# A change to a kernel

A Trainium2 kernel in raw Bass. Each change is traced through the code before it is run; then its result is given, and at the end why.

## The inputs

From the reference program:

~~~python
D_MODEL = 1024
BATCH = 1
SEQ = 256
DEPTH = 1
DEC_BATCH = 1
DEC_SEQ = 1024
PAST_LEN = 512
GRID_W = 64
MLA_HEADS = 8
MLA_NOPE = 64
MLA_ROPE = 32
MLA_V = 64
Q_LORA = 768
KV_LORA = 256
ROPE_BASE = 10000.0
Q_BLOCK = 128
HG_HEADS = 4
HG_DK = 128
HG_DV = 128
HG_CHUNK = 32
N_EXPERTS = 16
EC_FACTOR = 2
D_EXPERT = 1024
ALPHA = (2 * DEPTH) ** 0.25
BETA = (8 * DEPTH) ** -0.25
EPS = 1e-6
IN_WIDTHS = (Q_LORA, KV_LORA, MLA_ROPE, HG_HEADS * HG_DK, HG_HEADS * HG_DK, HG_HEADS * HG_DK,
             HG_HEADS * HG_DV, HG_HEADS * HG_DV, D_MODEL, D_MODEL)
IN_W = sum(IN_WIDTHS)
kernel_name = 'hybrid_mla_hgrn2_ec_flow_step'
~~~

The reference program's inputs, by name, type and shape:

~~~text
x_prompt: float32 [1, 256, 1024]
x_sample: float32 [1, 1024, 1024]
c: float32 [1, 1024]
cache_ckv: float32 [1, 1, 512, 256]
cache_kpe: float32 [1, 1, 512, 32]
state_hgrn: float32 [1, 1, 2, 4, 128, 128]
c_ctx: float32 [1024]
w_ada: float32 [1, 1024, 6144]
b_ada: float32 [1, 6144]
w_in: float32 [1, 1024, 5664]
mla_q_norm: float32 [1, 768]
mla_w_uq: float32 [1, 768, 768]
mla_kv_norm: float32 [1, 256]
mla_w_ukv: float32 [1, 256, 1024]
mla_w_o: float32 [1, 512, 1024]
hgrn_gamma: float32 [2, 2, 512]
hgrn_norm: float32 [1, 128]
hgrn_w_o: float32 [1, 512, 1024]
w_out: float32 [1, 1024, 1024]
ln1_g: float32 [1, 1024]
ln1_b: float32 [1, 1024]
moe_w_router: float32 [1, 1024, 16]
moe_w1: float32 [1, 16, 1024, 1024]
moe_w3: float32 [1, 16, 1024, 1024]
moe_w2: float32 [1, 16, 1024, 1024]
ln2_g: float32 [1, 1024]
ln2_b: float32 [1, 1024]
~~~

## The kernel

This version passes the check below. Parts that the changes do not touch are left out, as marked.

~~~python
import concourse.bass as bass
from concourse import mybir
from contextlib import ExitStack
P = 128
D = 1024
DK = D // P
LAT, CTX, PAST = 1024, 256, 512
TOK = LAT + CTX
KEYS = LAT + PAST + CTX
BLK = TOK // P
LBLK, PBLK = LAT // P, PAST // P
HEADS, NOPE, ROPE, VD = 8, 64, 32, 64
QKD = NOPE + ROPE
QL, KVL = 768, 256
QT_, KT_ = QL // P, KVL // P
# ... lines 16 to 19 left out
CAPL, CAPC = 2 * LAT // EXPERTS, 2 * CTX // EXPERTS
CAP = CAPL + CAPC
# ... lines 22 to 25 left out
UNIT = 256
# ... lines 27 to 31 left out
TCH = [(0, 512), (512, 512), (1024, 256)]
# ... lines 33 to 36 left out
        self.eng, self.sem, self.n, self.reg, self.per = eng, sem, 0, None, 0
    def link(self, ins):
        ins.then_inc(self.sem, 1)
        self.n += 1
        self.eng.wait_ge(self.sem, self.n if self.reg is None else self.reg * self.per + self.n)
    def enter(self, reg, per, first=0):
        self.n -= first * per
        self.reg, self.per, self.at = reg, per, self.n
# ... lines 45 to 47 left out
def flow_step(nc, x_prompt, x_sample, c, cache_ckv, cache_kpe, state_hgrn, c_ctx, w_ada, b_ada, w_in,
# ... lines 49 to 54 left out
    with ctx:
        def sem(name):
            return ctx.enter_context(nc.semaphore(name))
        WORDS = 53184
        arena = ctx.enter_context(nc.sbuf_tensor("arena", [P, WORDS], F32))
        ps = ctx.enter_context(nc.psum_tensor("ps", [P, 8, 512], F32))
# ... lines 61 to 63 left out
        def at(off, *dims):
            size = 1
            for d in dims:
                size *= d
            assert off + size <= WORDS, (off, dims)
            v = arena[:, off:off + size]
            if len(dims) == 2:
                v = v.rearrange("p (a b) -> p a b", b=dims[1])
            if len(dims) == 3:
                v = v.rearrange("p (a b c) -> p a b c", b=dims[1], c=dims[2])
            return v
        K0 = 50000
        ident, ones = at(K0, P), at(K0 + 128, P)
# ... lines 77 to 81 left out
        eps = at(K0 + 744, 1)
        small = at(K0 + 752, 48)
        rope_t = at(K0 + 816, 2, LAT)
        assert K0 + 816 + 2 * LAT <= WORDS
        hT = at(0, DK, TOK)
        xin = [at((10240 if b < 5 else 30464) + 1024 * b, D) for b in range(BLK)]
        cache_t, ckpe_t = at(15360, PBLK, KVL), at(16384, PBLK, QKD)
        kpc, nck, nkp = at(16768, CTX), at(17024, 2, KVL), at(17536, 2, QKD)
        vrow = at(17728, P)
        arow1 = at(17856, 512)
        cq = [at(10240 + TOK * n if n < 4 else 20480 + TOK * (n - 4), TOK) for n in range(QT_)]
        ring = [at(23040 + 2048 * s, DK, UNIT) for s in range(4)]
        prob = [at(23040 + 1536 * s, 1536) for s in range(2)]
        probT = [at(26112 + 1536 * s, 12, P) for s in range(2)]
        ckn = at(31232, KT_, KEYS)
        wkpe = at(34816, DK, QKD)
# ... lines 98 to 109 stand in the diff
        hq, hgate = at(25600, TOK), at(26880, TOK)
        kd, bd, ed, ke = ([at(28160 + 5120 * d + 1280 * n, TOK) for d in range(2)] for n in range(4))
        vh, vx = at(38400, BLK, P), at(39680, BLK, CPB, P)
# ... lines 113 to 116 left out
        reset = at(47872, TOK)
        dec = at(49152, 2, TOK // CHUNK)
        oh = at(10240, HG * TOK)
        gw = [at(20480 + 3072 * s, 24, P) for s in range(2)]
        mt = at(26624, DK * TOK)
# ... lines 122 to 133 left out
        HALFL = LAT // 2
# ... lines 135 to 153 left out
        ring_in = [sem(f"ring_in{s}") for s in range(4)]
# ... lines 155 to 158 left out
        xt_done, h_dve, h_act = sem("x_transposed"), sem("h_by_dve"), sem("h_by_act")
        dve_chain, act_chain, pool_chain = sem("dve_chain"), sem("act_chain"), sem("pool_chain")
        pr_mm, pr_dve, pr_act, ssq_mm, rs_read = (sem(n) for n in (
            "proj_matmuls", "proj_by_dve", "proj_squared", "ssq_matmuls", "ssq_read"))
        rs_rd = sem("rstd_ready")
        wkpe_in, cache_in, wukv_in = sem("wkpe_in"), sem("cache_in"), sem("wukv_in")
# ... lines 165 to 171 stand in the diff
        au_in, au_mm, au_ev, ar_out = [sem(f"ada_in{n}") for n in range(4)], sem("ada_matmuls"), sem("ada_copied"), sem("ada_rows_stored")
        vo_rd = sem("values_ones")
        br_in, g2_in = sem("ada_bias_in"), sem("g2_rows_in")
# ... lines 175 to 210 left out
        def chunk(t, n):
            return t[:, TCH[n][0]:TCH[n][0] + TCH[n][1]]
        W_IN = w_in[0].rearrange("(k p) n -> p k n", p=P)
        W_ADA = w_ada[0].rearrange("(k p) n -> p k n", p=P)
        W_UQ = w_uq[0].rearrange("(k p) n -> p k n", p=P)
        W_UKV = w_ukv[0].rearrange("(k p) n -> p k n", p=P)
        HCOLS = (O_HI, O_HF, O_HB, O_HG, O_HQ)
# ... lines 218 to 233 stand in the diff
        M0 = [sum(NCH[:r]) for r in range(QB + 1)]
        CPH = M0[QB]
        HALF = CPH // 2
# ... lines 237 to 240 left out
        def after_loop_wait(eng):
            eng.sem_inc(passed, 1)
        @block.sync
        def _(sp):
            for r, n, src in ((R_BADA, 48, b_ada.rearrange("a (r p) -> (a r) p", p=P)),
# ... lines 246 to 251 left out
                sp.dma_start(vrow[r:r + n, :], src).then_inc(vec_in, 16)
            sp.dma_start(ident, tables[:, 0:P]).then_inc(tab_in, 16)
            sp.dma_start(masks, tables[:, P:3 * P].rearrange("p (a b) -> p a b", b=P)).then_inc(tab_in, 16)
            sp.dma_start(rope_t[NOPE:QKD, :, :], rope).then_inc(tab_in, 16)
            sp.dma_start(rope_t[QKD:P, 0, :], rope[:, 1, :]).then_inc(tab_in, 16)
            def token_rows(b, lat, con):
                return lat[0, b * P:(b + 1) * P, :] if b < LBLK else con[0, (b - LBLK) * P:(b - LBLK + 1) * P, :]
            for s in range(4):
                sp.dma_start(ring[s], W_ADA[:, :, s * UNIT:(s + 1) * UNIT]).then_inc(ring_in[s], 16)
            for s in range(4):
                sp.wait_ge(unit_used, s + 1)
                sp.dma_start(ring[s], W_ADA[:, :, (s + 4) * UNIT:(s + 5) * UNIT]).then_inc(ring_in[s], 16)
            for b in range(BLK):
                sp.dma_start(xin[b], token_rows(b, x_sample, x_prompt)).then_inc(tokens_in_sem(b), 16)
            sp.dma_start(wkpe, W_IN[:, :, O_KPE - NOPE:O_KPE + ROPE]).then_inc(wkpe_in, 16)
            for s in (3, 0, 1, 2):
                sp.wait_ge(unit_used, s + 5)
                sp.dma_start(ring[s], W_IN[:, :, s * UNIT:(s + 1) * UNIT]).then_inc(ring_in[s], 16)
            sp.dma_start(cache_t, cache_ckv[0, 0].rearrange("(b p) f -> p b f", p=P)).then_inc(cache_in, 16)
            sp.wait_ge(memsets, 4)
            sp.dma_start(ckpe_t[:, :, NOPE:QKD],
# ... lines 273 to 281 stand in the diff
                for a in range(4):
                    sp.dma_start(aslot[a], W_ADA[:, :, bass.ds((16 + 4 * h + a) * P, P)]).then_inc(au_in[a], 16)
                sp.dma_start(brow[0:1, :], b_ada[:, bass.ds((16 + 4 * h) * P, 512)]).then_inc(br_in, 16)
# ... lines 285 to 288 left out
            sp.wait_ge(ex_dve, 4)
            sp.dma_start(new_ckv[0, 0].rearrange("(b p) f -> p b f", p=P), nck).then_inc(outs, 16)
            sp.wait_ge(ex_dve, 5)
            sp.dma_start(new_kpe[0, 0].rearrange("(b p) f -> p b f", p=P),
                         nkp[:, :, NOPE:QKD]).then_inc(outs, 16)
            sp.sem_inc(ar_out, 16)
            def ada_rows_out(h):
                sp.wait_ge(au_ev, h + 1)
                for g in range(2):
                    sp.dma_start(mod_rows[bass.ds(g * 48 + 16 + 4 * h, 4), :], arow[g:g + 97:32, :]).then_inc(ar_out, 16)
            def next_head(h):
# ... lines 300 to 306 stand in the diff
                next_head(2 * i + 1)
                pair_weights(i + 1)
            next_head(HEADS - 2)
            ada_rows_out(HEADS - 1)
            sp.sem_inc(fin_out, 16)
            sp.wait_ge(o_ev, QB * HEADS + 1)
            for n, col in enumerate(HCOLS):
                sp.dma_start(hw[n], W_IN[:, :, col:col + P]).then_inc(hw_in[n], 16)
            sp.dma_start(st0, state_hgrn[0, 0, :, 0].rearrange("d k v -> k d v")).then_inc(st_in, 16)
            with sp.Fori(1, HG) as h:
                for n, col in enumerate(HCOLS):
                    sp.wait_ge(hp_mm, 15 * h - 12 + 3 * n)
                    sp.dma_start(hw[n], W_IN[:, :, bass.ds(col + h * P, P)]).then_inc(hw_in[n], 16)
                sp.wait_ge(s_init, 2 * h)
                sp.dma_start(st0, state_hgrn[0, 0, :, bass.ds(h, 1)].rearrange("d a k v -> k d (a v)"))\
                    .then_inc(st_in, 16)
                sp.wait_ge(fin_rd, 2 * h)
                sp.dma_start(new_state[0, 0, :, bass.ds(h - 1, 1)].rearrange("d a k v -> k d (a v)"), fin)\
# ... lines 325 to 327 left out
            def merge_weights(s, col):
                sp.dma_start(gw[s][:, 0:8, :], W_IN[:, :, bass.ds(O_GA + col, P)]).then_inc(gw_in[s], 16)
                sp.dma_start(gw[s][:, 8:16, :], W_IN[:, :, bass.ds(O_GB + col, P)]).then_inc(gw_in[s], 16)
                sp.dma_start(gw[s][:, 16:20, :], W_OM[:, :, bass.ds(col, P)]).then_inc(gw_in[s], 16)
                sp.dma_start(gw[s][:, 20:24, :], W_OH[:, :, bass.ds(col, P)]).then_inc(gw_in[s], 16)
# ... lines 333 to 357 left out
            W = [w1, w3]
# ... lines 359 to 379 left out
            with sp.Fori(1, EXPERTS) as e:
                for n in range(8):
                    if n % 2 == 0:
                        sp.wait_ge(up_mm, 8 * e + n - 6)
                    src = W[n % 2][0, bass.ds(e, 1)].rearrange("a (k p) n -> p (a k) n", p=P)
                    sp.dma_start(wslot[n], src[:, :, (n // 2) * UNIT:(n // 2 + 1) * UNIT]).then_inc(w_in_sem[n // 2], 16)
                for n in range(4):
                    sp.wait_ge(dn_mm, 8 * e + 2 * n - 6)
                    src = w2[0, bass.ds(e, 1)].rearrange("a (k p) n -> p (a k) n", p=P)
                    sp.dma_start(wslot[8 + n], src[:, :, n * UNIT:(n + 1) * UNIT]).then_inc(w_in_sem[4 + n], 16)
# ... lines 390 to 399 left out
        def _(pe):
# ... lines 401 to 404 left out
            for half in range(2):
                for a in range(4):
                    pe.wait_ge(ring_in[a], 16 * half + 16)
                    for k in range(DK):
                        last = pe.matmul(ps[32 * a:32 * a + 2, 1, half * UNIT:(half + 1) * UNIT], scond[:, k, :],
                                         ring[a][:, k, :], start=(k == 0), stop=(k == DK - 1))
# ... lines 411 to 415 left out
            for b in range(BLK):
                pe.wait_ge(tokens_in_sem(b), 16)
                for half in range(2):
                    bank = 1 + 2 * (b % 2) + half
                    if b >= 2:
                        pe.wait_ge(h_act if half else h_dve, b - 1)
                    for q in range(4):
                        k = half * 4 + q
# ... lines 424 to 464 stand in the diff
                for b in range(PBLK):
                    last = pe.transpose(ps[:, (NPR + j) % 5, b * P:(b + 1) * P],
                                        cache_t[:, b, j * P:(j + 1) * P], ident)
                last.then_inc(ex_mm, 1)
            pr_free(pe, NPR + 2)
# ... lines 470 to 476 stand in the diff
                    last = pe.transpose(ps[:, (NPR + 3) % 5, b * KVL + k * P:b * KVL + (k + 1) * P],
                                        ckn[:, k, LAT + PAST + b * P:LAT + PAST + (b + 1) * P], ident)
            last.then_inc(ex_mm, 1)
            pr_free(pe, NPR + 4)
            for b in range(2):
                last = pe.transpose(ps[:, (NPR + 4) % 5, b * QKD:(b + 1) * QKD],
# ... lines 483 to 498 stand in the diff
                    for a in range(4):
                        pe.wait_ge(au_in[a], 16 * h + 16)
                    pe.wait_ge(br_in, 16 * h + 16)
# ... lines 502 to 505 left out
                    for a in range(4):
                        last = pe.matmul(ps[32 * a:32 * a + 2, 5, 0:P], ones[0:1, 0:2],
                                         brow[0:1, a * P:(a + 1) * P], start=False, stop=True)
                    last.then_inc(au_mm, 1)
                    pe.wait_ge(wsw_rd, h + 1)
                    for n in range(3):
# ... lines 512 to 541 stand in the diff
                        pe.wait_ge(p_rd, CPH * h + m + 1)
                        pe.wait_ge(pt_act if m % 2 else pt_dve, HALF * h + m // 2 + 1)
# ... lines 544 to 546 left out
                        last.then_inc(t_mm, 1)
                    def weighted(r, c):
# ... lines 549 to 555 stand in the diff
                        for q in range(n):
                            vb = 4 * c + q if n == 4 else LBLK + PBLK + q
# ... lines 558 to 579 left out
            pe.sem_inc(oo_mm, 2)
            with pe.Fori(0, HG) as h:
                pe.wait_ge(hw_in[0], HW0 + 16 * h + 16)
                for n in range(3):
                    for b in range(4 * n, min(4 * n + 4, BLK)):
                        for k in range(DK):
                            last = pe.matmul(ps[:, n, (b % 4) * P:(b % 4 + 1) * P], hT[:, k, b * P:(b + 1) * P],
# ... lines 587 to 646 left out
            with pe.Fori(0, DK // 2) as i:
                for s in range(2):
                    pe.wait_ge(gw_in[s], GW0 + 64 * i + 64)
                    for n in range(3):
                        u = 3 * s + n
                        bank = 4 * (u % 2)
# ... lines 653 to 715 left out
            def tokens_transposed(e):
                pe.wait_ge(xg_in, 32 * e + 32)
                for k in range(DK):
                    bank, c = 4 + k // 3, (k % 3) * CAP
# ... lines 720 to 724 left out
            def expert(e, more):
# ... lines 726 to 728 left out
                for f in range(DK):
                    bank, c = 2 * (f % 2), (f % 2) * P
# ... lines 731 to 773 left out
        def _(dve):
# ... lines 775 to 784 left out
            ch.link(dve.reciprocal(lb, t[:, 3]))
            ch.link(dve.tensor_scalar(oml, lb, -1.0, 1.0, ALU.mult, ALU.add))
# ... lines 787 to 793 left out
            for q in range(4):
                lo = 8 * (q // 2) + q % 2
                src = ps[:, 0, q * P:(q + 1) * P].rearrange("p (a r) -> p a r", r=32)
                for g in range(2):
                    ch.link(dve.tensor_tensor(modv[:, g, lo:lo + 7:2], src[:, :, g],
                                              vcol[:, R_BADA + lo:R_BADA + lo + 7:2], ALU.add))
            dve.tensor_scalar_add(modv[:, :, 8:16], modv[:, :, 8:16], 1.0).then_inc(mod_rd, 1)
            dve.wait_ge(mod_rd, 1)
            for b in range(BLK):
                gr = 0 if b < LBLK else 1
                dve.wait_ge(xt_done, 2 * b + 1)
                for q in range(4):
                    last = dve.tensor_scalar(hT[:, q, b * P:(b + 1) * P],
                                             ps[:, 1 + 2 * (b % 2), q * P:(q + 1) * P],
# ... lines 808 to 881 stand in the diff
                        w = 512 if NCH[r] == 3 else CTX
                        o = 8 * (r % 2) + (c if NCH[r] == 3 else 3)
# ... lines 884 to 900 left out
                    for r in range(QB):
# ... lines 902 to 915 left out
                        dve.tensor_tensor(om[vo:vo + VD, bass.ds(i * TOK + ORDER[r] * P, P)],
                                          ps[vo:vo + VD, 5, 0:P], rin[vo:vo + VD, :], ALU.mult).then_inc(o_ev, 1)
            ch.leave(HEADS // 2)
            dve.sem_inc(am_rd, 2)
            dve.sem_inc(u_free, 2)
            dve.sem_inc(tail_rd, 1)
            with dve.Fori(0, HG) as h:
# ... lines 923 to 949 left out
                def add_backward(s):
                    b = SEQ[s][1]
                    dve.wait_ge(oo_mm, NS * h + s + 3)
                    dst = oh[:, bass.ds(h * TOK + b * P, P)]
# ... lines 954 to 994 left out
                dst = oh[:, bass.ds(h * TOK, TOK)]
# ... lines 996 to 1003 left out
            with dve.Fori(0, DK // 2) as i:
                ch.enter(i, 12)
                for s in range(2):
                    for n in range(3):
                        u = 3 * s + n
                        w, bank = TCH[n][1], 4 * (u % 2)
# ... lines 1010 to 1095 left out
            def expert(e, more):
# ... lines 1097 to 1111 left out
                for d in range(1, DK, 2):
# ... lines 1113 to 1117 left out
                    if d % 4 == 1 and d > 1 or d == DK - 1:
                        half = 0 if d < DK - 1 else 1
                        dve.wait_ge(yb_mm, 2 * e + half + 1)
                        dve.tensor_scalar(yl[:, half * 512:(half + 1) * 512], ps[:, 4 + half, :],
                                          gate_s[:, 0:1], None, ALU.mult).then_inc(yl_rd, 1)
            dve.sem_inc(hid_ev, 2)
            dve.sem_inc(yt_dve, 1)
            dve.sem_inc(yl_rd, 1)
# ... lines 1126 to 1138 left out
            def scales(b):
                o = 18 * b
                dve.wait_ge(sd_rd, BLK + b + 1)
                ch.link(dve.reciprocal(st8[:, o + 15:o + 16], st8[:, o + 14:o + 15]))
                dve.scalar_tensor_tensor(st8[:, o + 16:o + 17], st8[:, o + 12:o + 13], -1.0,
                                         st8[:, o + 15:o + 16], op0=ALU.mult, op1=ALU.mult).then_inc(nm_rd, 1)
            dve.wait_ge(ln2_in, 32)
            stats(0)
            for b in range(BLK):
# ... lines 1148 to 1151 left out
                dve.tensor_tensor(zt8[b], zt8[b], ln2gb, ALU.mult).then_inc(zg_rd, 1)
        @block.scalar
        def _(act):
# ... lines 1155 to 1161 left out
            for b in range(BLK):
                gr = 0 if b < LBLK else 1
                act.wait_ge(xt_done, 2 * b + 2)
                for q in range(4):
                    k = 4 + q
                    last = act.activation(hT[:, k, b * P:(b + 1) * P],
                                          ps[:, 2 + 2 * (b % 2), q * P:(q + 1) * P], ACT.Identity,
# ... lines 1169 to 1191 stand in the diff
                for n in range(4):
                    act.wait_ge(v_mm, 4 * i + n + 1)
                    w = 4 if n < 3 else 2
                    for s in range(2):
# ... lines 1196 to 1201 stand in the diff
                    act.wait_ge(ar_out, 32 * h + 16)
# ... lines 1203 to 1211 stand in the diff
                        for c in range(NCH[r]):
                            w = 512 if NCH[r] == 3 else CTX
                            act.activation(prob[r % 2][:, c * 512:c * 512 + w], ps[:, (M0[r] + c) % 5, 0:w],
                                           ACT.Exp, bias=att[:, o + 4:o + 5], scale=SCALE).then_inc(p_rd, 1)
                    probs(0)
                    for r in range(QB):
                        for c in range(NCH[r]):
                            m = M0[r] + c
                            if m % 2:
                                act.wait_ge(t_mm, CPH * h + m + 1)
                                w = 4 if NCH[r] == 3 else 2
                                act.activation(probT[r % 2][:, 4 * c:4 * c + w, :].rearrange("p a b -> p (a b)"),
                                               ps[:, 7, 0:w * P], ACT.Copy).then_inc(pt_act, 1)
                        if r + 1 < QB:
                            probs(r + 1)
            act.sem_inc(ket_rd, 2)
            act.sem_inc(hs_read, 3)
            with act.Fori(0, HG) as h:
                def proj(m, dst, func):
                    for n in range(3):
                        act.wait_ge(hp_mm, 15 * h + 3 * m + n + 1)
                        act.activation(chunk(dst, n), ps[:, 3 * (m % 2) + n, 0:TCH[n][1]], func).then_inc(hp_act, 1)
                def decays(d):
                    act.wait_ge(cs_rd, 2 * h + d + 1)
                    act.activation(ed[d], bd[d], ACT.Exp).then_inc(e_rd, 1)
                    act.activation(bd[d], bd[d], ACT.Exp, scale=-1.0).then_inc(e_rd, 1)
                def log_f(d):
                    act.wait_ge(hp_act, 15 * h + 6 + 3 * d)
                    act.activation(bd[d], kd[d], ACT.Ln, bias=lb[:, d, bass.ds(h, 1)],
                                   scale=oml[:, d, bass.ds(h, 1)]).then_inc(ln_rd, 1)
                proj(0, vh.rearrange("p b v -> p (b v)"), ACT.Copy)
# ... lines 1243 to 1251 left out
                def keys_out(s):
# ... lines 1253 to 1255 left out
                    act.activation(ket[s % 2], ps[:, 6 + s % 2, 0:P], ACT.Copy).then_inc(ket_rd, 1)
# ... lines 1257 to 1269 left out
                for n in range(3):
                    act.wait_ge(hss_mm, 3 * h + n + 1)
                    act.activation(chunk(bd[1], n), ps[:, (6, 7, 5)[n], 0:TCH[n][1]], ACT.Sqrt, bias=eps,
                                   scale=1.0 / P).then_inc(hs_read, 1)
            with act.Fori(0, DK // 2) as i:
                for u in range(6):
                    w, bank = TCH[u % 3][1], 4 * (u % 2)
# ... lines 1277 to 1279 left out
            for b in range(BLK + 3):
                if b < BLK:
# ... lines 1282 to 1288 left out
                    act.activation(zn[q], zt[q], ACT.Identity, bias=st5[:, 16:17],
                                   scale=st5[:, 15:16]).then_inc(zn_rd, 1)
# ... lines 1291 to 1300 left out
            def tokens_in(e):
                for n in range(3):
                    act.wait_ge(xe_mm, 3 * e + n + 1)
                    w = 3 if n < 2 else 2
                    act.activation(xeT[:, 3 * n:3 * n + w, :].rearrange("p a b -> p (a b)"),
                                   ps[:, 4 + n, 0:w * CAP], ACT.Copy).then_inc(xe_ev, 1)
            def expert(e, more):
# ... lines 1308 to 1313 left out
                for d in range(0, DK, 2):
                    act.wait_ge(dn_mm, 8 * e + d + 1)
                    act.activation(yt[:, d, 0:CAPL], ps[:, d % 4, 0:CAPL], ACT.Copy,
                                   scale=modv[:, 0, 40 + d:41 + d])
                    act.activation(yt[:, d, CAPL:CAP], ps[:, d % 4, CAPL:CAP], ACT.Copy,
                                   scale=modv[:, 1, 40 + d:41 + d]).then_inc(yt_act, 1)
                for half in range(2):
                    act.wait_ge(yb_mm, 2 * e + half + 1)
                    act.activation(yc[0:CAPC, half * 512:(half + 1) * 512], ps[0:CAPC, 6 + half, :], ACT.Copy,
                                   scale=gate_s[0:CAPC, 1:2]).then_inc(yc_rd, 1)
            act.sem_inc(yt_act, 1)
            act.sem_inc(yc_rd, 1)
# ... lines 1326 to 1329 left out
            for b in range(BLK):
                o = 18 * b
                act.wait_ge(var_rd, BLK + b + 1)
                act.activation(st8[:, o + 14:o + 15], st8[:, o + 13:o + 14], ACT.Sqrt, bias=eps).then_inc(sd_rd, 1)
                act.wait_ge(nm_rd, BLK + b + 1)
                act.activation(zt8[b], rows8[b], ACT.Identity, bias=st8[:, o + 16:o + 17],
                               scale=st8[:, o + 15:o + 16]).then_inc(zn_rd, 1)
        @block.gpsimd
        def _(pool):
            pool.memset(arow1, 0.0).then_inc(pads, 1)
            pool.memset(ones, 1.0).then_inc(memsets, 1)
            pool.memset(eps, EPS).then_inc(memsets, 1)
# ... lines 1342 to 1352 stand in the diff
                last.then_inc(wsw_rd, 1)
            pool.wait_ge(o_ev, QB * HEADS + 1)
            pool.wait_ge(ar_out, 32 * HEADS + 16)
# ... lines 1356 to 1358 left out
            pool.memset(reset[:, 0:TOK:CHUNK], 0.0).then_inc(pool_chain, 1)
            pool.wait_ge(pool_chain, 3)
            with pool.Fori(0, HG) as h:
                pool.wait_ge(hp_act, 15 * h + 3)
                after_loop_wait(pool)
                for cc in range(CPB):
                    rows = slice(cc * CHUNK, (cc + 1) * CHUNK)
# ... lines 1366 to 1371 left out
            for b in range(BLK):
                g, q = (0 if b < LBLK else 1), b % 2
                pool.wait_ge(zg_rd, b + 1)
                pool.tensor_tensor(zn[q], zn[q], ln1bb, ALU.add).then_inc(x1_rd, 1)
# ... lines 1376 to 1380 left out
                pool.tensor_tensor(h2[q], h2[q], shb[g], ALU.add).then_inc(h2_rd, 1)
# ... lines 1382 to 1391 left out
            def scatter(e):
# ... lines 1393 to 1395 left out
                pool.indirect_dma_start(acc_rows, bass.IndirectOffsetOnAxis(
                    ap=idx_s[:, 0:1].bitcast(U32), axis=0), yl, None, compute_op=ALU.add).then_inc(sc_out, 16)
# ... lines 1398 to 1446 left out
~~~

## The check

Each version is built for the chip and then run in the instruction-level simulator with its race detector on. The run must end, and the outputs must be finite and agree with the reference within bounds. A version can fail by a data race, a semaphore race, a deadlock, NaN or inf, wrong values, a read of memory that it has not written, or a refusal by the build. The simulator fills memory that was never written with NaN and refuses most reads of bytes that still belong to an earlier tile.

## Change 1, to the kernel above

~~~diff
--- before.py
+++ after.py
@@ -98,12 +98,12 @@
         vhead = [at(34816 + 1792 * s, KEYS // P, P) for s in range(2)]
         aslot = [at(o, DK, P) for o in (29184, 30208, 38400, 39424)]
         brow, arow, rin = at(47488, 512), at(40448, P), at(40576, P)
-        kT, qT = at(41984, KEYS), at(43776, TOK)
+        kT, qT = [at(o, KEYS) for o in (41984, 48064)], at(43776, TOK)
         rsk, qm = at(43776, TOK), at(45056, TOK)
-        wuq, wukk = at(46336, QT_, P), at(47104, KT_, NOPE)
+        wuq, wukk = at(46336, QT_, P), at(40704, KT_, 2 * NOPE)
         wukv = at(47232, KT_, 2 * VD)
         sqr = [at(48064 + 512 * s, 512) for s in range(3)]
-        rtmp = at(48064, LAT)
+        rtmp = at(18368, LAT)
         om = at(15360, HG * TOK)
         att = at(K0 + 800, 16)
         hw = [at(20480 + 1024 * s, DK, P) for s in range(5)]
@@ -165,7 +165,8 @@
         ex_mm, ex_dve = sem("extra_matmuls"), sem("extra_by_dve")
         outs = sem("stores_done")
         qm_rd = sem("query_factors_ready")
-        wq_in, qkv_mm, q_rd, k_rd = sem("wq_in"), sem("qk_proj_matmuls"), sem("q_ready"), sem("k_ready")
+        wq_in, q_mm, q_rd = sem("wq_in"), sem("q_proj_matmuls"), sem("q_ready")
+        k_mm, k_act, k_dve = sem("k_proj_matmuls"), sem("k_by_act"), sem("k_by_dve")
         s_mm, nb_rd, p_rd, t_mm = sem("score_matmuls"), sem("neg_max_ready"), sem("probs_ready"), sem("probs_transposed")
         pt_dve, pt_act, pv_mm, o_ev = sem("probsT_by_dve"), sem("probsT_by_act"), sem("pv_matmuls"), sem("o_evacuated")
         wv_in, v_mm, v_ev, wsw_rd = sem("value_weights_in"), sem("value_matmuls"), sem("values_ready"), sem("swapped_ready")
@@ -218,16 +219,19 @@
         W_OM = w_o_mla[0].rearrange("(k p) n -> p k n", p=P)
         W_OH = w_o_hg[0].rearrange("(k p) n -> p k n", p=P)
         NPR = 27
+        FIRST = [*range(QT_, QT_ + KT_), None, *range(QT_)]
+        def squares(pos):
+            return 3 * sum(o is not None for o in FIRST[:pos])
         def pr_free(eng, i):
             j = i - 5
             if j < 0:
                 return
-            if j < 24:
-                eng.wait_ge(pr_act, j + 1)
-            elif j < NPR:
+            if j >= NPR:
+                eng.wait_ge(ex_dve, j - NPR + 1)
+            elif FIRST[j // 3] is None:
                 eng.wait_ge(pr_dve, j + 1)
             else:
-                eng.wait_ge(ex_dve, j - NPR + 1)
+                eng.wait_ge(pr_act, squares(j // 3) + j % 3 + 1)
         QB = BLK
         ORDER = [*range(LBLK, BLK), *range(LBLK)]
         NCH = [1 if j >= LBLK else 3 for j in ORDER]
@@ -273,9 +277,10 @@
                          cache_kpe[0, 0].rearrange("(b p) f -> p b f", p=P)).then_inc(cache_in, 16)
             def head_weights(h):
                 sp.dma_start(wuq[:, :, 0:QKD], W_UQ[:, :, bass.ds(h * QKD, QKD)]).then_inc(wq_in, 16)
-                sp.dma_start(wukk, W_UKV[:, :, bass.ds(h * (NOPE + VD), NOPE)]).then_inc(wq_in, 16)
             def pair_weights(i):
                 for s in range(2):
+                    sp.dma_start(wukk[:, :, s * NOPE:(s + 1) * NOPE],
+                                 W_UKV[:, :, bass.ds((2 * i + s) * (NOPE + VD), NOPE)]).then_inc(wv_in, 16)
                     sp.dma_start(wukv[:, :, s * VD:(s + 1) * VD],
                                  W_UKV[:, :, bass.ds((2 * i + s) * (NOPE + VD) + NOPE, VD)]).then_inc(wv_in, 16)
             def ada_weights(h):
@@ -300,7 +305,7 @@
                 ada_rows_out(h)
                 sp.wait_ge(au_mm, h + 1)
                 ada_weights(h + 1)
-                sp.wait_ge(qkv_mm, 2 * h + 2)
+                sp.wait_ge(q_mm, h + 1)
                 head_weights(h + 1)
             with sp.Fori(0, HEADS // 2 - 1) as i:
                 next_head(2 * i)
@@ -424,41 +429,36 @@
                         last = pe.transpose(ps[:, bank, q * P:(q + 1) * P], xin[b][:, k * P:(k + 1) * P],
                                             ident)
                     last.then_inc(xt_done, 1)
-            pe.wait_ge(h_act, BLK)
-            pe.wait_ge(h_dve, BLK)
             pe.wait_ge(memsets, 1)
-            def sums(o):
+            def sums(pos):
+                o = FIRST[pos]
                 for n in range(3):
-                    i = o * 3 + n
-                    pe.wait_ge(pr_act, i + 1)
-                    if o >= QT_:
+                    q = squares(pos) + n
+                    pe.wait_ge(pr_act, q + 1)
+                    if o < QT_:
                         pe.wait_ge(rs_read, 3)
-                    pe.matmul(ps[:, 5 + n, 0:TCH[n][1]], ones, sqr[i % 3][:, 0:TCH[n][1]],
+                    pe.matmul(ps[:, 5 + n, 0:TCH[n][1]], ones, sqr[q % 3][:, 0:TCH[n][1]],
                               start=(o in (0, QT_)), stop=(o in (QT_ - 1, QT_ + KT_ - 1))).then_inc(ssq_mm, 1)
-            for o in range(QT_ + KT_):
-                s = o // 2
-                if o % 2 == 0:
-                    pe.wait_ge(ring_in[s], 48)
+            for pos, o in enumerate(FIRST):
+                if o is None:
+                    pe.wait_ge(wkpe_in, 16)
+                elif o % 2 == 0:
+                    pe.wait_ge(ring_in[o // 2], 48)
                 for n in range(3):
-                    pr_free(pe, o * 3 + n)
+                    pr_free(pe, pos * 3 + n)
+                    if pos == 0:
+                        pe.wait_ge(h_act, min(4 * n + 4, BLK))
+                        pe.wait_ge(h_dve, min(4 * n + 4, BLK))
+                    out = ps[0:QKD if o is None else P, (pos * 3 + n) % 5, 0:TCH[n][1]]
                     for k in range(DK):
-                        last = pe.matmul(ps[:, (o * 3 + n) % 5, 0:TCH[n][1]],
-                                         ring[s][:, k, (o % 2) * P:(o % 2 + 1) * P], chunk(hT[:, k], n),
-                                         start=(k == 0), stop=(k == DK - 1))
+                        w = wkpe[:, k, :] if o is None else ring[o // 2][:, k, (o % 2) * P:(o % 2 + 1) * P]
+                        last = pe.matmul(out, w, chunk(hT[:, k], n), start=(k == 0), stop=(k == DK - 1))
                     last.then_inc(pr_mm, 1)
-                if o % 2 == 1:
-                    pe.wait_ge(pr_mm, o * 3 + 3)
+                if o is not None and o % 2 == 1:
+                    pe.wait_ge(pr_mm, pos * 3 + 3)
                     pe.sem_inc(unit_used, 1)
-                if o >= 1:
-                    sums(o - 1)
-            pe.wait_ge(wkpe_in, 16)
-            for n in range(3):
-                pr_free(pe, 24 + n)
-                for k in range(DK):
-                    last = pe.matmul(ps[0:QKD, (24 + n) % 5, 0:TCH[n][1]], wkpe[:, k, :], chunk(hT[:, k], n),
-                                     start=(k == 0), stop=(k == DK - 1))
-                last.then_inc(pr_mm, 1)
-            sums(QT_ + KT_ - 1)
+                if pos >= 1 and FIRST[pos - 1] is not None:
+                    sums(pos - 1)
             pe.wait_ge(cache_in, 32)
             for j in range(2):
                 pr_free(pe, NPR + j)
@@ -470,7 +470,8 @@
             for b in range(PBLK):
                 last = pe.transpose(ps[0:QKD, (NPR + 2) % 5, b * P:(b + 1) * P], ckpe_t[:, b, :], ident)
             last.then_inc(ex_mm, 1)
-            pe.wait_ge(rs_rd, 9)
+            sums(len(FIRST) - 1)
+            pe.wait_ge(rs_rd, 7)
             pr_free(pe, NPR + 3)
             for b in range(2):
                 for k in range(KT_):
@@ -483,16 +484,25 @@
                                     kpc[0:QKD, b * P:(b + 1) * P], ident[0:QKD, 0:QKD])
             last.then_inc(ex_mm, 1)
             pe.wait_ge(ex_dve, 5)
-            pe.wait_ge(qm_rd, 4)
             with pe.Fori(0, HEADS // 2) as i:
-                pe.wait_ge(wv_in, 32 * i + 32)
+                pe.wait_ge(wv_in, 64 * i + 64)
                 for kb in range(KEYS // P):
                     for k in range(KT_):
                         last = pe.matmul(ps[:, kb // 4, (kb % 4) * P:(kb % 4 + 1) * P],
                                          ckn[:, k, kb * P:(kb + 1) * P], wukv[:, k, :],
                                          start=(k == 0), stop=(k == KT_ - 1))
-                    if kb % 4 == 3 or kb == KEYS // P - 1:
+                    if kb % 4 == 3:
                         last.then_inc(v_mm, 1)
+                for k in range(KT_):
+                    last = pe.matmul(ps[:, 3, 256:512], wukk[:, k, :], ckn[:, k, LAT + PAST:KEYS],
+                                     start=(k == 0), stop=(k == KT_ - 1))
+                last.then_inc(v_mm, 1)
+                pe.wait_ge(rs_read, 6)
+                for n in range(3):
+                    for k in range(KT_):
+                        last = pe.matmul(ps[:, (4, 6, 7)[n], :], wukk[:, k, :], ckn[:, k, n * 512:(n + 1) * 512],
+                                         start=(k == 0), stop=(k == KT_ - 1))
+                    last.then_inc(k_mm, 1)
                 for s in range(2):
                     h = 2 * i + s
                     pe.wait_ge(o_ev, QB * h + 1)
@@ -512,30 +522,20 @@
                         if s == 0:
                             pe.wait_ge(v_ev, 4 * i + n + 1)
                         for k in range(QT_):
-                            pe.matmul(ps[:, n, 0:TCH[n][1]], wuq[:, k, :], chunk(cq[k], n),
-                                      start=(k == 0), stop=(k == QT_ - 1))
-                    for k in range(KT_):
-                        last = pe.matmul(ps[0:NOPE, 2, 256:512], wukk[:, k, :], ckn[:, k, LAT + PAST:KEYS],
-                                         start=(k == 0), stop=(k == KT_ - 1))
-                    last.then_inc(qkv_mm, 1)
-                    if s == 0:
-                        pe.wait_ge(v_ev, 4 * i + 4)
-                    pe.wait_ge(au_ev, h + 1)
-                    for n in range(3):
-                        for k in range(KT_):
-                            last = pe.matmul(ps[0:NOPE, 3 + n, :], wukk[:, k, :], ckn[:, k, n * 512:(n + 1) * 512],
-                                             start=(k == 0), stop=(k == KT_ - 1))
-                    last.then_inc(qkv_mm, 1)
+                            last = pe.matmul(ps[:, n, 0:TCH[n][1]], wuq[:, k, :], chunk(cq[k], n),
+                                             start=(k == 0), stop=(k == QT_ - 1))
+                    last.then_inc(q_mm, 1)
                     def scores(r, c):
                         m, j = M0[r] + c, ORDER[r]
                         if m == 0:
-                            pe.wait_ge(q_rd, 4 * h + 4)
-                        if m == 2:
-                            pe.wait_ge(k_rd, h + 1)
+                            pe.wait_ge(q_rd, 3 * h + 3)
+                            pe.wait_ge(qm_rd, 2)
+                            pe.wait_ge(k_act, 2 * i + 2)
+                            pe.wait_ge(k_dve, i + 1)
                         if m >= 5:
                             pe.wait_ge(p_rd, CPH * h + m - 4)
                         w, lo = (512, c * 512) if j < LBLK else (CTX, LAT + PAST)
-                        pe.matmul(ps[:, m % 5, 0:w], qT[:, j * P:(j + 1) * P], kT[:, lo:lo + w],
+                        pe.matmul(ps[:, m % 5, 0:w], qT[:, j * P:(j + 1) * P], kT[s][:, lo:lo + w],
                                   start=True, stop=True).then_inc(s_mm, 1)
                     def turned(r, c):
                         m = M0[r] + c
@@ -549,7 +549,7 @@
                         m = M0[r] + c
                         if c == 0:
                             if r == 0:
-                                pe.wait_ge(k_rd, h + 1)
+                                pe.wait_ge(au_ev, h + 1)
                             pe.wait_ge(o_ev, QB * h + r + 1)
                         pe.wait_ge(pt_act if m % 2 else pt_dve, HALF * h + m // 2 + 2)
                         n = 4 if NCH[r] == 3 else 2
@@ -808,74 +808,69 @@
                                              modv[:, gr, 8 + q:9 + q], modv[:, gr, q:q + 1],
                                              ALU.mult, ALU.add)
                 last.then_inc(h_dve, 1)
-            for o in range(QT_ + KT_):
+            for pos, o in enumerate(FIRST):
                 for n in range(3):
-                    i = o * 3 + n
+                    i = pos * 3 + n
                     dve.wait_ge(pr_mm, i + 1)
-                    if o < QT_:
-                        dst = chunk(cq[o], n)
-                    else:
-                        lo = TCH[n][0] if n < 2 else LAT + PAST
-                        dst = ckn[:, o - QT_, lo:lo + TCH[n][1]]
+                    lo = TCH[n][0] if n < 2 else LAT + PAST
+                    if o is None:
+                        if n == 2:
+                            dve.tensor_copy(kpc[0:QKD, :], ps[0:QKD, i % 5, 0:CTX]).then_inc(rs_rd, 1)
+                        dve.tensor_copy(kT[0][NOPE:QKD, lo:lo + TCH[n][1]],
+                                        ps[NOPE:QKD, i % 5, 0:TCH[n][1]]).then_inc(pr_dve, 1)
+                        continue
+                    dst = chunk(cq[o], n) if o < QT_ else ckn[:, o - QT_, lo:lo + TCH[n][1]]
                     dve.tensor_scalar(dst, ps[:, i % 5, 0:TCH[n][1]], vcol[:, R_QN + o:R_QN + o + 1],
                                       None, ALU.mult).then_inc(pr_dve, 1)
-            for n in range(3):
-                i = 24 + n
-                dve.wait_ge(pr_mm, i + 1)
-                lo = TCH[n][0] if n < 2 else LAT + PAST
-                if n == 2:
-                    dve.tensor_copy(kpc[0:QKD, :], ps[0:QKD, i % 5, 0:CTX]).then_inc(rs_rd, 1)
-                dve.tensor_copy(kT[NOPE:QKD, lo:lo + TCH[n][1]],
-                                ps[NOPE:QKD, i % 5, 0:TCH[n][1]]).then_inc(pr_dve, 1)
-            dve.wait_ge(pr_dve, NPR)
-            rt = rtmp[NOPE:QKD, :]
-            kr = kT[NOPE:QKD, 0:LAT]
-            dve.wait_ge(ssq_mm, 24)
-            swap = [n ^ 1 for n in range(32)]
-            ch.link(dve.stream_shuffle(rt, kr, swap))
-            ch.link(dve.tensor_tensor(rt, rt, rope_t[NOPE:QKD, 1, :], ALU.mult))
-            ch.link(dve.tensor_tensor(kr, kr, rope_t[NOPE:QKD, 0, :], ALU.mult))
-            dve.tensor_tensor(kr, kr, rt, ALU.add).then_inc(rs_rd, 1)
-            dve.wait_ge(rs_read, 3)
-            dve.reciprocal(qm, qm).then_inc(rs_rd, 1)
-            dve.wait_ge(rs_read, 6)
-            dve.reciprocal(rsk, rsk).then_inc(rs_rd, 1)
-            dve.wait_ge(rs_rd, 4)
+                if o is None:
+                    dve.wait_ge(pr_dve, 3 * pos + 3)
+                    rt, kr = rtmp[NOPE:QKD, :], kT[0][NOPE:QKD, 0:LAT]
+                    swap = [n ^ 1 for n in range(32)]
+                    ch.link(dve.stream_shuffle(rt, kr, swap))
+                    ch.link(dve.tensor_tensor(rt, rt, rope_t[NOPE:QKD, 1, :], ALU.mult))
+                    ch.link(dve.tensor_tensor(kr, kr, rope_t[NOPE:QKD, 0, :], ALU.mult))
+                    dve.tensor_tensor(kr, kr, rt, ALU.add).then_inc(rs_rd, 1)
+                    dve.wait_ge(rs_read, 3)
+                    dve.reciprocal(rsk, rsk).then_inc(rs_rd, 1)
+                    dve.wait_ge(rs_rd, 3)
+                    for k in range(KT_):
+                        dve.tensor_tensor(ckn[:, k, 0:LAT], ckn[:, k, 0:LAT], rsk[:, 0:LAT],
+                                          ALU.mult).then_inc(rs_rd, 1)
+                        dve.tensor_tensor(ckn[:, k, LAT + PAST:], ckn[:, k, LAT + PAST:], rsk[:, LAT:TOK],
+                                          ALU.mult).then_inc(rs_rd, 1)
             for k in range(KT_):
-                dve.tensor_tensor(ckn[:, k, 0:LAT], ckn[:, k, 0:LAT], rsk[:, 0:LAT], ALU.mult).then_inc(rs_rd, 1)
-                dve.tensor_tensor(ckn[:, k, LAT + PAST:], ckn[:, k, LAT + PAST:], rsk[:, LAT:TOK],
-                                  ALU.mult).then_inc(rs_rd, 1)
-            dve.wait_ge(ex_mm, 1)
-            dve.tensor_copy(ckn[:, 0, LAT:LAT + PAST], ps[:, NPR % 5, :]).then_inc(ex_dve, 1)
-            dve.wait_ge(ex_mm, 2)
-            dve.tensor_copy(ckn[:, 1, LAT:LAT + PAST], ps[:, (NPR + 1) % 5, :]).then_inc(ex_dve, 1)
+                dve.wait_ge(ex_mm, k + 1)
+                dve.tensor_copy(ckn[:, k, LAT:LAT + PAST], ps[:, (NPR + k) % 5, :]).then_inc(ex_dve, 1)
             dve.wait_ge(ex_mm, 3)
-            dve.tensor_copy(kT[NOPE:QKD, LAT:LAT + PAST], ps[NOPE:QKD, (NPR + 2) % 5, :]).then_inc(ex_dve, 1)
-            dve.wait_ge(rs_rd, 8)
-            dve.sem_inc(rs_rd, 1)
-            ch.link(dve.tensor_tensor(qm[NOPE:QKD, 0:LAT], qm[NOPE:QKD, 0:LAT], rope_t[NOPE:QKD, 0, :], ALU.mult))
-            ch.link(dve.tensor_tensor(qm[QKD:P, 0:LAT], qm[QKD:P, 0:LAT], rope_t[QKD:P, 0, :], ALU.mult))
-            dve.memset(qm[QKD:P, LAT:TOK], 0.0).then_inc(qm_rd, 1)
+            dve.tensor_copy(kT[0][NOPE:QKD, LAT:LAT + PAST], ps[NOPE:QKD, (NPR + 2) % 5, :]).then_inc(ex_dve, 1)
             dve.wait_ge(ex_dve, 3)
-            dve.tensor_copy(kT[QKD:P, :], kT[NOPE:QKD, :]).then_inc(qm_rd, 1)
-            dve.wait_ge(qm_rd, 2)
-            dve.sem_inc(qm_rd, 2)
+            dve.tensor_copy(kT[0][QKD:P, :], kT[0][NOPE:QKD, :]).then_inc(qm_rd, 1)
             dve.wait_ge(ex_mm, 4)
             dve.tensor_copy(nck.rearrange("p a b -> p (a b)"), ps[:, (NPR + 3) % 5, :]).then_inc(ex_dve, 1)
             dve.wait_ge(ex_mm, 5)
             dve.tensor_copy(nkp.rearrange("p a b -> p (a b)"), ps[:, (NPR + 4) % 5, 0:2 * QKD]).then_inc(ex_dve, 1)
+            dve.wait_ge(rs_read, 6)
+            ch.link(dve.reciprocal(qm, qm))
+            dve.tensor_tensor(qm[NOPE:QKD, 0:LAT], qm[NOPE:QKD, 0:LAT], rope_t[NOPE:QKD, 0, :], ALU.mult)
+            dve.memset(qm[QKD:P, LAT:TOK], 0.0)
+            ch.link(dve.tensor_tensor(qm[QKD:P, 0:LAT], qm[QKD:P, 0:LAT], rope_t[QKD:P, 0, :], ALU.mult))
             dve.sem_inc(o_ev, 1)
             dve.sem_inc(pt_dve, 1)
             dve.wait_ge(outs, 32)
             with dve.Fori(0, HEADS // 2) as i:
                 ch.enter(i, 2 * (3 * (QB - 2) + 2 + QB - (QB - 2)))
+                for n in range(1, 3):
+                    dve.wait_ge(k_mm, 3 * i + n + 1)
+                    for s in range(2):
+                        last = dve.tensor_copy(kT[s][0:NOPE, n * 512:(n + 1) * 512],
+                                               ps[s * NOPE:(s + 1) * NOPE, 5 + n, :])
+                last.then_inc(k_dve, 1)
                 for s in range(2):
                     h = 2 * i + s
-                    dve.wait_ge(qkv_mm, 2 * h + 1)
+                    dve.wait_ge(q_mm, h + 1)
                     for n in range(3):
                         dve.tensor_tensor(chunk(qT, n), ps[:, n, 0:TCH[n][1]], chunk(qm, n),
                                           ALU.mult).then_inc(q_rd, 1)
-                    dve.tensor_copy(kT[0:NOPE, LAT + PAST:KEYS], ps[0:NOPE, 2, 256:512]).then_inc(q_rd, 1)
                     def chunk_max(r, c):
                         m = M0[r] + c
                         dve.wait_ge(s_mm, CPH * h + m + 1)
@@ -1169,23 +1164,25 @@
                                           bias=modv[:, gr, k:k + 1], scale=modv[:, gr, 8 + k:9 + k])
                 last.then_inc(h_act, 1)
             act.wait_ge(memsets, 2)
-            for o in range(QT_ + KT_):
+            def root_mean(dst, first, size):
                 for n in range(3):
-                    i = o * 3 + n
-                    act.wait_ge(pr_dve, i + 1)
-                    if i >= 3:
-                        act.wait_ge(ssq_mm, i - 2)
-                    act.activation(sqr[i % 3][:, 0:TCH[n][1]], ps[:, i % 5, 0:TCH[n][1]],
+                    act.wait_ge(ssq_mm, first + n)
+                    act.activation(chunk(dst, n), ps[:, 5 + n, 0:TCH[n][1]], ACT.Sqrt, bias=eps,
+                                   scale=1.0 / size).then_inc(rs_read, 1)
+            for pos, o in enumerate(FIRST):
+                if o is None:
+                    root_mean(rsk, 3 * KT_ - 2, KVL)
+                    continue
+                for n in range(3):
+                    q = squares(pos) + n
+                    act.wait_ge(pr_dve, 3 * pos + n + 1)
+                    if q >= 3:
+                        act.wait_ge(ssq_mm, q - 2)
+                    act.activation(sqr[q % 3][:, 0:TCH[n][1]], ps[:, (3 * pos + n) % 5, 0:TCH[n][1]],
                                    ACT.Square).then_inc(pr_act, 1)
-                if o == QT_:
-                    for n in range(3):
-                        act.wait_ge(ssq_mm, 16 + n)
-                        act.activation(chunk(qm, n), ps[:, 5 + n, 0:TCH[n][1]], ACT.Sqrt, bias=eps,
-                                       scale=1.0 / QL).then_inc(rs_read, 1)
-            for n in range(3):
-                act.wait_ge(ssq_mm, 22 + n)
-                act.activation(chunk(rsk, n), ps[:, 5 + n, 0:TCH[n][1]], ACT.Sqrt, bias=eps,
-                               scale=1.0 / KVL).then_inc(rs_read, 1)
+            root_mean(qm, 3 * (QT_ + KT_) - 2, QL)
+            act.wait_ge(qm_rd, 1)
+            act.activation(kT[1][NOPE:P, :], kT[0][NOPE:P, :], ACT.Copy).then_inc(qm_rd, 1)
             act.sem_inc(pt_act, 1)
             act.wait_ge(vo_rd, 2)
             with act.Fori(0, HEADS // 2) as i:
@@ -1196,6 +1193,13 @@
                         src = ps[:, n, 0:w * P].rearrange("p (a b) -> p a b", b=P)[:, :, s * VD:(s + 1) * VD]
                         last = act.activation(vhead[s][:, 4 * n:4 * n + w, s * VD:(s + 1) * VD], src, ACT.Copy)
                     last.then_inc(v_ev, 1)
+                for bank, lo, src in ((3, LAT + PAST, slice(256, 512)), (4, 0, slice(0, 512))):
+                    if bank == 4:
+                        act.wait_ge(k_mm, 3 * i + 1)
+                    for s in range(2):
+                        last = act.activation(kT[s][0:NOPE, lo:lo + src.stop - src.start],
+                                              ps[s * NOPE:(s + 1) * NOPE, bank, src], ACT.Copy)
+                    last.then_inc(k_act, 1)
                 for s in range(2):
                     h = 2 * i + s
                     act.wait_ge(au_mm, h + 1)
@@ -1203,9 +1207,6 @@
                     for a in range(4):
                         last = act.activation(arow[32 * a:32 * a + 2, :], ps[32 * a:32 * a + 2, 5, 0:P], ACT.Copy)
                     last.then_inc(au_ev, 1)
-                    act.wait_ge(qkv_mm, 2 * h + 2)
-                    act.activation(kT[0:NOPE, 0:1536], ps[0:NOPE, 3:6, :].rearrange("p a b -> p (a b)"),
-                                   ACT.Copy).then_inc(k_rd, 1)
                     def probs(r):
                         o = 8 * (r % 2)
                         act.wait_ge(nb_rd, QB * h + r + 1)
@@ -1342,11 +1343,11 @@
             pool.memset(ckpe_t, 0.0).then_inc(memsets, 1)
             pool.wait_ge(memsets, 3)
             pool.sem_inc(memsets, 1)
-            pool.wait_ge(ex_mm, 3)
+            pool.wait_ge(pr_mm, 9)
             pool.memset(vhead[0][:, :, VD:P], 1.0).then_inc(vo_rd, 1)
             pool.memset(vhead[1][:, :, 0:VD], 1.0).then_inc(vo_rd, 1)
             with pool.Fori(0, HEADS) as h:
-                pool.wait_ge(wq_in, 32 * h + 32)
+                pool.wait_ge(wq_in, 16 * h + 16)
                 after_loop_wait(pool)
                 for n in range(2):
                     last = pool.tensor_copy(wuq[:, :, QKD + n:P:2], wuq[:, :, NOPE + 1 - n:QKD:2])
~~~

### Trace

1. Hunks in order.
- Layout: `kT` becomes two tiles at 41984 and 48064; `wukk` moves to 40704 with doubled width; `rtmp` moves to 18368.
- Semaphores: `qkv_mm` and `k_rd` give way to `q_mm`, `k_mm`, `k_act`, `k_dve`.
- `FIRST`, `squares`, `pr_free`: projection order is 6, 7, None, 0..5; banks are `(3*pos+n) % 5`.
- Sync: `wukk` loads per pair on `wv_in`; `next_head` waits `q_mm`.
- PE projection: waits on `h_act`/`h_dve` move into `pos == 0`; `sums` uses `rs_read`, banks 5..7, `sqr`.
- PE extras: `sums(8)` is placed after the cache transposes; `rs_rd` target is 7.
- PE pair loop: values in banks 0..3, keys in banks 3, 4, 6, 7; `wv_in` is 64 per pair; `v_mm` is 4 per pair.
- PE head loop: three query groups in banks 0..2; `scores` waits `q_rd`, `qm_rd`, `k_act`, `k_dve`; `weighted` waits `au_ev`.
- DVE: rotary work and key scaling move into the None slot; query factors come last; key copies from banks 6 and 7.
- ACT: `root_mean` for `rsk` and `qm`, copy into `kT[1]`, key copies from banks 3 and 4.
- Pool: value ones wait on `pr_mm` 9; `wq_in` is 16 per head.

2. Layout in words. `kT[0]` is 41984..43776 and `kT[1]` is 48064..49856, below `K0` = 50000. `sqr` is 48064..49600, inside `kT[1]`. Could ACT write `kT[1]` while PE still reads `sqr`? `root_mean(qm, 22, QL)` waits `ssq_mm` 22, 23, 24, the last being the final `sqr` read, and the copy follows on ACT. Closed. `wukk` is 40704..40960; `xin[9]` ends at 40704 and `rin` ends at 40704, so it is free. `rtmp` is 18368..19392; `arow1` ends at 18368, `cq[4]` starts at 20480, and `om` covers it only later. Closed.

3. Counting. `squares` gives 0, 3, 6, 6, 9, .. for positions 0, 1, 2, 3, 4. Tile i = 11 (pos 3, n 2) frees j = 6, which is the None slot, through `pr_dve` 7. Tile 14 frees j = 9: `pr_act` 6+0+1 = 7, the first square of pos 3. Tile 27 frees j = 22 (pos 7, n 1): `squares(7)` = 18, so `pr_act` 20, matching that square. `ex_dve` covers j ≥ 27. Is the PSUM slot reuse inside the projection sound? Yes; ACT itself waits `pr_dve` for its tile, so `pr_act` covers the DVE read too.

4. Entry to the projection. Removed: `pe.wait_ge(h_act, BLK)` and `pe.wait_ge(h_dve, BLK)` with BLK = 10. Added at `pos == 0`: `pe.wait_ge(h_act, min(4 * n + 4, BLK))` and the same on `h_dve`, giving 4, 8, 10 for n = 0, 1, 2.
For the SBUF side: n = 0 reads `hT` columns 0..511, blocks 0..3; n = 1 reads 512..1023, blocks 4..7; n = 2 reads blocks 8, 9. The thresholds cover the `hT` reads exactly.

5. The old waits also guarded PSUM. The transposes use `bank = 1 + 2 * (b % 2) + half`: block 8 fills banks 1 and 2, block 9 fills banks 3 and 4. DVE reads `ps[:, 1 + 2 * (b % 2), ...]`, so block 8 is read from bank 1, followed by `last.then_inc(h_dve, 1)`, making it 9. ACT reads bank 2 for block 8, making `h_act` 9.
The projection writes `ps[0:P, (pos * 3 + n) % 5, ...]`: n = 0 bank 0, n = 1 bank 1, n = 2 bank 2.
- n = 0, bank 0: earlier readers are DVE's `modv` reads, before block 0 on DVE, covered by `h_dve` 4. Ordered.
- n = 1, bank 1: required is `h_dve` 9; the wait is only 8.
- n = 2, bank 2: the wait is 10 on both. Ordered.

6. Could some other wait order n = 1 behind DVE's block 8 read? Before it PE executes, for b = 8, waits of 7; for b = 9, `pe.wait_ge(h_act if half else h_dve, b - 1)` = 8. Then `memsets` 1, `ring_in[3]` 48 and `pr_free(pe, 1)`, which returns because j = -4. `ring_in[3]` comes from a DMA released by `unit_used` 8, an increment on the PE side before the tokens. None follows from `h_dve` 9. DVE's block 8 waits `xt_done` 17, raised by PE after block 8's transposes into bank 1; that orders only the start of the read. So PE's write of bank 1 with `start=True` and DVE's read of bank 1 at block 8 are unordered, on all 128 partitions. The time used by block 9's transposes and eight matmuls makes the read likely to finish first, but that is timing, not a semaphore. The Trainium skill's PSUM page says a TensorE write and a VectorE read in the same bank and quadrant must be guarded, and that the hardware does not arbitrate.

7. Remaining places: sums. `sums(0)` waits `pr_act` 1..3 and writes banks 5..7. Query sums start at `start=(o in (0, QT_))`; `rs_read` 3 guarantees ACT has read the key sums. `root_mean(rsk, 4, KVL)` waits `ssq_mm` 4, 5, 6, raised by `sums(1)`, issued at pos 2. PE tiles at pos 2 need `pr_act` at most 4, so there is no cycle.

8. `rs_rd`: kpc 1, rotary 2, reciprocal 3, four scalings to 7; PE waits 7. DVE waits 3 before scaling. The key squares read PSUM rather than `ckn`, so scaling in place does not harm them.

9. Pair loop. `wv_in` carries four DMAs of 16 per pair, 64. `wukk` gives head s partitions 64s..64s+63; copies from `ps[64:128]` to `kT[1][0:64]` have legal starts. Bank 3 holds values in columns 0..255 and keys in 256..511; the fourth `v_mm` is raised after the keys, so ACT reads both when finished. In the first pair banks 6 and 7 are guarded by `rs_read` 6, in later pairs by PE's `pt_dve` and `pt_act` waits in `weighted`. `k_act` is 2 per pair, `k_dve` 1, `q_rd` 3 per head, and `scores` waits 2i+2, i+1, 3h+3. `qm_rd` reaches 2 through DVE and ACT. These agree.

10. Pool. The ones go over `wkpe` (34816..35584) and old `xin`; `pr_mm` 9 is the third None tile, so `wkpe` has been read. The `unit_used` wait for `aslot` stands in left-out lines; the final count is still 12.

11. Weighing. The first fault is the early wait at `pos == 0`, n = 1: 8 where bank 1 needs 9. It is missing on every schedule as an ordering, even where the clock hides it, and occurs before any of the later areas. Values would probably be right in a timed run, but the race detector is expected to report PE's write against DVE's read in bank 1. Forecast: a data race.

Verdict before the run: it fails with a data race (chance of passing: 8 in 100).

### Result

The version failed with a data race.

~~~text
PsumBankConflict: PSUM bank conflict (core 0): PE WRITE(ps) and the earlier DVE READ(ps) both use PSUM bank 1, partitions 0-31, and nothing orders them: the earlier instruction is DVE instruction #56 and engine PE is only synchronized with DVE instructions through #52.
Prior Instruction I-4100 : DVE TensorScalarPtr out=[dt.float32@arena_set+4864:[[53184, 128], [1, 128]]] in=[dt.float32@ps_set+896:[[4096, 128], [1, 128]], dt.float32@arena_set+50571:[[53184, 128], [1, 1]], dt.float32@arena_set+50563:[[53184, 128], [1, 1]]] op0=AluOpType.mult reverse0=False op1=AluOpType.add reverse1=False apply_transpose=False is_tensor_scalar_addr=False is_scalar_tensor_tensor=False is_tensor_tensor_scan=False negate_second_output=False  update:S[h_by_dve]++1
Current Instruction I-787 :  PE Matmult wait:S[h_by_dve]>=8 out=[dt.float32@ps_set+512:[[4096, 128], [1, 512]]] in=[dt.float32@arena_set+512:[[53184, 128], [1, 512]], dt.float32@arena_set+29184:[[53184, 128], [1, 128]]] start_tensor_calc=True stop_tensor_calc=False tile_size=(128, 128) tile_position=(0, 0) 
~~~

## Trying a fix

Steps 5 and 6 found this fault. The message's PE write at `ps_set+512` is tile n = 1, waiting `S[h_by_dve]>=8`; DVE #56 at `ps_set+896` is block 8's last bank 1 read. A repair must raise this DVE threshold to 9.

~~~diff
--- before.py
+++ after.py
@@ -449,5 +449,5 @@
                     if pos == 0:
                         pe.wait_ge(h_act, min(4 * n + 4, BLK))
-                        pe.wait_ge(h_dve, min(4 * n + 4, BLK))
+                        pe.wait_ge(h_dve, min(5 * n + 4, BLK))
                     out = ps[0:QKD if o is None else P, (pos * 3 + n) % 5, 0:TCH[n][1]]
                     for k in range(DK):
~~~

The `h_dve` targets become 4, 9, 10. Nine is raised by block 8's last read, so bank 1 is free before n = 1; n = 2 still waits for all ten blocks on both engines. No cycle arises, since every block's transposes precede the projection. The printed counts, banks and addresses of the later pair loop agree on recounting. The remaining risk is a second fault hidden behind this one, perhaps over a left-out tile or wait. Chance of passing: 85 in 100.

The patched version passed the check.

The run confirms that `h_dve` 9 before n = 1 orders the bank 1 write, and no second fault showed; the patched version was not run on a chip. The patch cures the fault with a real completion count. It gives up only the overlap of n = 1 with DVE's block 8 evacuation. The target of 4 at n = 0 adds no wait: PE has already waited for 8 on both `h_dve` and `h_act` before block 9's transposes. No other printed place needs the same mend. Raising this threshold to exactly 9 is not the only repair, as the try says it must be: the old wait for all ten blocks would order the write too, at the cost of the overlap.

## Why change 1 failed

The Trainium skill's PSUM page gives the deciding rule: a TensorE write and a VectorE access to one bank and quadrant must be ordered, since the hardware does not arbitrate. Before the change, `pe.wait_ge(h_act, BLK)` and `pe.wait_ge(h_dve, BLK)` held every projection matmul until all ten blocks were evacuated. A chip could raise `PSUM_COLLISION` or take wrong `hT` values if the two overlap; whether they would is not run.

The trace in hindsight. The forecast was right. Steps 5 and 6 decided it, and they hold. The remark in step 6 that the read is likely to finish first is a timing guess, not run. Step 10 leaned on left-out lines for the `aslot` wait. The patched version's pass, with only the `h_dve` wait changed, settles for the simulator the layout, count, `sums` and key-copy doubts of steps 2, 3 and 7 to 10; it settles nothing about the chip.

To carry over. When one full wait is split into per-chunk thresholds, work out each threshold from the PSUM bank the new matmul overwrites as well as from the SBUF columns it reads, because the old wait may have guarded both.
